# A change to a kernel

A Trainium2 kernel in Tile. Each change is traced through the code before it is run; then its result is given, and at the end why.

## The inputs

From the reference program:

~~~python
D_MODEL = 2048
BATCH = 1
SEQ = 512
DEPTH = 2
N_HEADS_MLA = 8
QK_NOPE_DIM = 128
QK_ROPE_DIM = 64
V_HEAD_DIM = 128
Q_LORA_RANK = 512
KV_LORA_RANK = 256
D_MLA = N_HEADS_MLA * V_HEAD_DIM
ROPE_THETA = 10000.0
Q_BLOCK = 128
POOL_WINDOWS = (2, 4, 8, 16)
N_POOL_GROUPS = 4
POOL_GROUP_DIM = 128
D_POOL = N_POOL_GROUPS * POOL_GROUP_DIM
N_CONV_HEADS = 4
CONV_HEAD_DIM = 128
D_CONV = N_CONV_HEADS * CONV_HEAD_DIM
CONV_WIDTH = 3
D_MIX = D_MLA + D_POOL + D_CONV
SPLIT_SIZES = (Q_LORA_RANK, KV_LORA_RANK, QK_ROPE_DIM, D_MLA, D_POOL, D_POOL, D_CONV, D_CONV, D_CONV, D_CONV)
D_IN_PROJ = sum(SPLIT_SIZES)
LN_EPS = 1e-5
RMS_EPS = 1e-6
DEEPNORM_ALPHA = (2 * DEPTH) ** 0.25
DEEPNORM_BETA = (8 * DEPTH) ** -0.25
DEPTH_2 = 1
D_MIX_2 = D_MODEL
WIDTH_A = D_MIX_2 // 2
WIDTH_B = D_MIX_2 - WIDTH_A
CHUNK = 128
HEADS_A = 8
DH_A = WIDTH_A // HEADS_A
HEADS_B = 16
DH_B = WIDTH_B // HEADS_B
EPS = 1e-6
D_IN = sum(SPLIT_SIZES_2)
_drawn_inputs = setup_inputs
def setup_inputs(seed=0):
    out = dict(first_inputs(seed))
    for name, value in second_inputs(seed + 1).items():
        if name != "x":
            out[name + "_2"] = value
    return out
def setup_inputs(seed=0):
    import zlib
    import numpy as np
    out = dict(_drawn_inputs(seed))
    spreads = {}
    factors = {'emb_ln_g': 4.664,
     'emb_ln_b': 4.542,
     'q_norm_g': 8.0,
     'kv_norm_g': 8.0,
     'pool_scale': 3.975,
     'b_out': 39.936,
     'ln_g': 3.599,
     'ln_b': 3.256,
     'b_ada_2': 15.752,
     'ln_v_b_2': 64.0,
     'norm_g_2': 2.765,
     'ln_v_g_2': 6.971,
     'b_s_2': 6.475}
    for name, (base, spread) in spreads.items():
        noise = np.random.default_rng([zlib.crc32(name.encode()), seed]).standard_normal(out[name].shape)
        drawn = base * np.exp(spread * noise) if base else spread * noise
        out[name] = __import__('jax').numpy.asarray(drawn.astype(out[name].dtype))
    for name, factor in factors.items():
        out[name] = (out[name] * factor).astype(out[name].dtype)
    return out
~~~

## The kernel

This version passes the check below. Parts that the changes do not touch are left out, as marked.

~~~python
import math
from contextlib import ExitStack
import concourse.bass as bass
import concourse.tile as tile
from concourse import mybir
from concourse.masks import make_identity
from concourse._compat import with_exitstack
F32 = mybir.dt.float32
F32R = mybir.dt.float32r
I32 = mybir.dt.int32
AF = mybir.ActivationFunctionType
ALU = mybir.AluOpType
ADD, SUB, MUL, MAX, MIN = ALU.add, ALU.subtract, ALU.mult, ALU.max, ALU.min
P = 128
S_LEN = 512
D = 2048
KD = D // P
TB = S_LEN // P
DEPTH = 2
ALPHA = (2 * DEPTH) ** 0.25
MLA_SCALE = (128 + 64) ** -0.5
NEG = -1.0e30
LN_EPS = 1e-5
RMS_EPS = 1e-6
OUT_JOINT = 2
PACE_MLA = (3.0, 2.0, 2.0)
PACE_FOX = (2.5, 1.5, 1.5)
PACE_LN = ((14.0, 4.0), (7.0, 1.5))
PACE_LN2 = ((24.0, 4.0), (14.0, 1.0))
PACE_ADA = 14.0
WINDOWS = (2, 4, 8, 16)
PTJ = 384
PTN = 4 * PTJ + P
def f32(ap):
    return ap.bitcast(F32)
@with_exitstack
def tile_model(ctx: ExitStack, tc: tile.TileContext, a: dict, out: bass.AP, stop=None):
    nc = tc.nc
    ctx.enter_context(tc.manual_schedule(engines={mybir.EngineType.PE}))
    V, S, G, T, Y = nc.vector, nc.scalar, nc.gpsimd, nc.tensor, nc.sync
    pool = ctx.enter_context(tc.tile_pool(name="sb", bufs=1))
    psum = ctx.enter_context(tc.tile_pool(name="ps", bufs=2, space=bass.MemoryType.PSUM))
    dram = ctx.enter_context(tc.tile_pool(name="dr", bufs=1, space=bass.MemoryType.DRAM))
    def sb(shape, tag, dtype=F32, bufs=1):
        return pool.tile(shape, dtype, tag=tag, name=tag, bufs=bufs)
    def ps(tag, shape=(P, 512)):
        return psum.tile(list(shape), F32, tag=tag, name=tag, bufs=2)
# ... lines 48 to 58 left out
    HI = sb([P, KD, S_LEN], "HI", F32R)
    LO = sb([P, KD, S_LEN], "LO", F32R)
    MZ = sb([P, KD, S_LEN], "MZ")
    res_d = dram.tile([S_LEN, D], F32, name="res_d")
    mod_d = dram.tile([3, D], F32, name="mod_d")
    fr_d = dram.tile([16, S_LEN], F32, name="fr_d")
    def z_block(tb):
        return MZ[:, 4 * tb:4 * tb + 4, :].rearrange("p k n -> p (k n)")
    def rows_of(tb):
        return slice(tb * P, (tb + 1) * P)
    def cols_of(nf):
        return slice(nf * 512, (nf + 1) * 512)
    def bcast(row_ap, tag, width=D, into=None):
        t = sb([P, width], tag) if into is None else into
        Y.dma_start(t, row_ap.partition_broadcast(P))
        return t
    def split(hi, lo, src):
        S.copy(hi, src)
        V.tensor_tensor(lo, src, f32(hi), op=SUB)
    def tmp(shape=(P, 512), dtype=F32):
        return sb(list(shape), "tmp", dtype, bufs=2)
    clock = [0.0]
    live = []
    class Side:
        def __init__(self, gen, delay):
            self.gen, self.due, self.done = gen, clock[0] + delay, False
        def step(self):
            d = next(self.gen, None)
            if d is None:
                self.done = True
                live.remove(self)
            else:
                self.due = clock[0] + d
    def spawn(gen, delay=0.0):
        side = Side(gen, delay)
        live.append(side)
        return side
    def tick(units=1.0):
        clock[0] += units
        for side in list(live):
            while not side.done and side.due <= clock[0]:
                side.step()
    def finish(side):
        while not side.done:
            side.step()
    raw_tags = ["wr"]
    raw_next = [0]
    def raw_tile():
        raw_next[0] += 1
        return sb([P, 1024], raw_tags[raw_next[0] % len(raw_tags)], bufs=2)
    def wslots():
        return sb([P, 512], "wh", F32R, bufs=4), sb([P, 512], "wl", F32R, bufs=4)
    def wsplit(raw, k, c):
        n = min(k, 512 // c)
        parts = []
        for k0 in range(0, k, n):
            hi, lo = wslots()
            split(hi[:, 0:n * c], lo[:, 0:n * c], raw[:, k0 * c:(k0 + n) * c])
            parts += [(hi[:, j * c:(j + 1) * c], lo[:, j * c:(j + 1) * c]) for j in range(n)]
        return parts
    def load_half(w, half, c0, width=P):
        raw = raw_tile()
        Y.dma_start(raw[:, 0:8 * width].rearrange("p (k c) -> p k c", c=width),
                    w[half * 1024:(half + 1) * 1024, c0:c0 + width].rearrange("(k p) c -> p k c", p=P))
        return raw
    def load_cols(w, c0, rev=False):
        parts = {}
        for half in ((1, 0) if rev else (0, 1)):
            p = wsplit(load_half(w, half, c0), 8, P)
            for j in range(8):
                parts[8 * half + j] = p[j]
        return parts
    def load_dest(w, c0, half, dest):
        raw = load_half(w, half, c0)
        hi, lo = dest[0][half], dest[1][half]
        for q in range(2):
            c = slice(q * 512, (q + 1) * 512)
            split(hi[:, c], lo[:, c], raw[:, c])
        return {8 * half + j: (hi[:, j * P:(j + 1) * P], lo[:, j * P:(j + 1) * P]) for j in range(8)}
    def load_stacked(w, c0, width, gap, tags):
        parts = {}
        n = gap + width
        for half in range(2):
            raw = load_half(w, half, c0, width)[:, 0:8 * width].rearrange("p (k c) -> p k c", c=width)
            t = sb([P, 1024], tags[half], F32R)
            if gap > width:
                zero = tmp([P, 512])
                V.memset(zero[:, 0:8 * n], 0.0)
                V.tensor_copy(t[:, 0:8 * n], zero[:, 0:8 * n])
            t = t[:, 0:8 * n].rearrange("p (k c) -> p k c", c=n)
            split(t[:, :, 0:width], t[:, :, gap:n], raw)
            for j in range(8):
                parts[8 * half + j] = t[:, j, :]
        return parts
    def load_rows(w, r0, c0, c=512):
        raw = raw_tile()
        Y.dma_start(raw[:, 0:2 * c].rearrange("p (k c) -> p k c", k=2),
                    w[r0:r0 + 256, c0:c0 + c].rearrange("(k p) c -> p k c", p=P))
        return wsplit(raw, 2, c)
    def mm3(dst, lh, ll, rh, rl, start, stop_):
        T.matmul(dst, lhsT=lh, rhs=rh, start=start, stop=False)
        T.matmul(dst, lhsT=lh, rhs=rl, start=False, stop=False)
        T.matmul(dst, lhsT=ll, rhs=rh, start=False, stop=stop_)
    def proj_span(acc, parts, t0, t1, rev=False, need=None):
        ks = list(range(8, 16)) + list(range(8)) if rev else list(range(KD))
        for k in ks:
            if need is not None:
                need(k)
            mm3(acc[:, t0:t1], *parts[k], HI[:, k, t0:t1], LO[:, k, t0:t1], k == ks[0], k == ks[-1])
            tick((t1 - t0) / 512)
    def stacked_span(acc, parts, t0, t1, need=None):
        for k in range(KD):
            if need is not None:
                need(k)
            m = parts[k].shape[1]
            T.matmul(acc[0:m, t0:t1], lhsT=parts[k], rhs=HI[:, k, t0:t1], start=k == 0, stop=False)
            T.matmul(acc[0:m, t0:t1], lhsT=parts[k], rhs=LO[:, k, t0:t1], start=False, stop=k == KD - 1)
            tick((t1 - t0) / 768)
    def proj(w, c0, rev=False):
        acc = ps("acc")
        proj_span(acc, load_cols(w, c0, rev), 0, S_LEN, rev)
        return acc
    def gate2(dst, acc):
        t = tmp()
        S.activation(t, acc, AF.Tanh, scale=0.5)
        V.scalar_tensor_tensor(out=dst, in0=t, scalar=1.0, in1=acc, op0=ADD, op1=MUL)
    def rsqrt(dst, src, mul, eps):
        n = dst.shape[1]
        t = sb([P, 4], "rsq", bufs=2)
        V.tensor_scalar(t[:, 0:n], in0=src, scalar1=mul, scalar2=eps, op0=MUL, op1=ADD)
        G.tensor_tensor(dst, t[:, 0:n], mhalf[:, 0:n], op=ALU.pow)
    def new_stats():
        return sb([P, 4, 6], "stats", bufs=4)
    def to_features(tbs, norm, gcol, bcol, keep, lead, pace, count):
        tok = slice(tbs[0] * P, tbs[0] * P + 256)
        for tb in tbs:
            norm(tb)
        yield lead
        for b in range(8):
            c = 2 * b
            tp = ps("pt", (P, 2, 256))
            for ci in range(2):
                for t, tb in enumerate(tbs):
                    T.transpose(tp[:, ci, t * P:(t + 1) * P], z_block(tb)[:, (c + ci) * P:(c + ci + 1) * P], ident)
            x = tmp([P, 2, 256])
            for ci in range(2):
                g, o = gcol(c + ci), bcol(c + ci)
                if b % 2:
                    S.activation(x[:, ci, :], tp[:, ci, :], AF.Identity, scale=g, bias=o)
                else:
                    V.tensor_scalar(x[:, ci, :], in0=tp[:, ci, :], scalar1=g, scalar2=o, op0=MUL, op1=ADD)
            split(HI[:, c:c + 2, tok], LO[:, c:c + 2, tok], x)
            count[0] += 1
            yield pace
        if keep:
            for tb in tbs:
                yield 8.0
                Y.dma_start(res_d[rows_of(tb), :], z_block(tb))
    def normalise(tb, stats):
        z = z_block(tb)
        mv = sb([P, 2], "mv", bufs=4)
        V.bn_aggr(mv, stats)
        rstd = sb([P, 1], "rstd", bufs=4)
        rsqrt(rstd, mv[:, 1:2], 1.0, LN_EPS)
        for nf in range(4):
            p = z[:, cols_of(nf)]
            V.tensor_scalar(p, in0=p, scalar1=mv[:, 0:1], scalar2=rstd, op0=SUB, op1=MUL)
# ... lines 226 to 240 left out
        V.reduce_sum(s1, ss, axis=mybir.AxisListType.X)
# ... lines 242 to 249 left out
    for tb in range(2):
        for h in range(2):
            c = slice(h * 1024, (h + 1) * 1024)
            Y.dma_start(z_block(tb)[:, c], a["x"][0, rows_of(tb), c])
    Y.dma_start(cst, a["consts"])
    def vectors(srcs, tag):
        vrow = tmp()
        n = 0
        for src in srcs:
            Y.dma_start(vrow[n:n + src.shape[0], 0:P], src)
            n += src.shape[0]
        vps = ps("at")
        T.transpose(vps[:, 0:n], vrow[0:n, 0:P], ident[0:n, 0:n])
        v = sb([P, n], tag)
        V.tensor_copy(v, vps[:, 0:n])
        return v
    def col(v, n):
        return lambda k: v[:, n + k:n + k + 1]
    def rows128(x):
        return x.rearrange("l (k p) -> (l k) p", p=P)
# ... lines 270 to 274 left out
    V.tensor_scalar(vec[:, 12:20], in0=vec[:, 12:20], scalar1=0.5, scalar2=None, op0=MUL)
    cond = sb([P, 16], "cond")
    S.activation(cond, vec[:, 44:60], AF.Tanh, scale=0.5)
    V.scalar_tensor_tensor(out=cond, in0=cond, scalar=1.0, in1=vec[:, 44:60], op0=ADD, op1=MUL)
    V.tensor_scalar(cond, in0=cond, scalar1=0.5, scalar2=None, op0=MUL)
    for tb in range(2, TB):
        Y.dma_start(z_block(tb), a["x"][0, rows_of(tb), :])
    def emb_norm(tb):
        st = new_stats()
        for nf in range(4):
            V.bn_stats(st[:, nf, :], z_block(tb)[:, cols_of(nf)])
        normalise(tb, st)
    half_count = [[0], [0]]
    halves = [spawn(to_features((0, 1), emb_norm, col(emb_v, 0), col(emb_v, 16), True, 100.0, 0.5, half_count[0])),
              spawn(to_features((2, 3), emb_norm, col(emb_v, 0), col(emb_v, 16), True, 5.0, 1.5, half_count[1]), 4.0)]
    halves[0].step()
    def qg(l, k):
        return vec[:, l * 4 + k:l * 4 + k + 1]
    def kvg(l, k):
        return vec[:, 8 + l * 2 + k:9 + l * 2 + k]
    def psc(l, k):
        return vec[:, 12 + l * 4 + k:13 + l * 4 + k]
    def cw(l, w, k):
        return vec[:, 20 + l * 12 + w * 4 + k:21 + l * 12 + w * 4 + k]
    rc = sb([P, 512], "rc")
    rsn = sb([P, 512], "rs")
    def rotary_tables():
        w = sb([P, 3, 528], "pt")
# ... lines 303 to 306 left out
        V.tensor_scalar(ang, in0=ang, scalar1=cst[:, 0:1], scalar2=None, op0=MUL)
# ... lines 308 to 310 left out
        c2 = math.floor((two_pi - c1) * 2.0 ** 20) / 2.0 ** 20
        c3 = two_pi - c1 - c2
        lim = 3.1415925
        for dst, quarter in ((rsn, 0.0), (rc, 0.25)):
            V.tensor_scalar(k_, in0=ang, scalar1=1.0 / two_pi, scalar2=quarter, op0=MUL, op1=ADD)
            V.tensor_scalar(k_, in0=k_, scalar1=magic, scalar2=None, op0=ADD)
            V.tensor_scalar(k_, in0=k_, scalar1=magic, scalar2=None, op0=SUB)
            V.scalar_tensor_tensor(out=r_, in0=k_, scalar=-c1, in1=ang, op0=MUL, op1=ADD)
            V.scalar_tensor_tensor(out=r_, in0=k_, scalar=-c2, in1=r_, op0=MUL, op1=ADD)
            V.scalar_tensor_tensor(out=r_, in0=k_, scalar=-c3, in1=r_, op0=MUL, op1=ADD)
            if quarter:
                V.tensor_scalar(r_, in0=r_, scalar1=math.pi / 2, scalar2=None, op0=ADD)
            V.tensor_scalar(r_, in0=r_, scalar1=lim, scalar2=-lim, op0=MIN, op1=MAX)
            S.activation(dst, r_, AF.Sin)
        V.tensor_scalar(rsn, in0=rsn, scalar1=cst[:, 1:2], scalar2=None, op0=MUL)
    def ada_steps(pace):
        w = a["w_ada_2"][0]
        for j in range(12):
            acc = sb([P, 512], "ada")
            for kk in range(8):
                t = raw_tile().rearrange("p (k c) -> p k c", k=2)
                Y.dma_start(t, w[kk * 256:(kk + 1) * 256, j * 512:(j + 1) * 512].rearrange("(k p) c -> p k c", p=P))
                for k2 in range(2):
                    k = 2 * kk + k2
                    if k == 0:
                        V.tensor_scalar(acc, in0=t[:, 0, :], scalar1=cond[:, 0:1], scalar2=None, op0=MUL)
                    else:
                        V.scalar_tensor_tensor(out=acc, in0=t[:, k2, :], scalar=cond[:, k:k + 1], in1=acc,
                                               op0=MUL, op1=ADD)
                yield pace
            row = ps("at")
            T.matmul(row[0:1, :], lhsT=ones[:, 0:1], rhs=acc, start=True, stop=True)
            rb = tmp()
            Y.dma_start(rb[0:1, :], a["b_ada_2"][:, j * 512:(j + 1) * 512])
            V.tensor_tensor(rb[0:1, :], row[0:1, :], rb[0:1, :], op=ADD)
            if 4 <= j < 8:
                ng = tmp()
                Y.dma_start(ng[0:1, :], a["norm_g_2"][:, (j - 4) * 512:(j - 3) * 512])
                V.scalar_tensor_tensor(out=rb[0:1, :], in0=rb[0:1, :], scalar=1.0, in1=ng[0:1, :],
                                       op0=ADD, op1=MUL)
            Y.dma_start(mod_d[j // 4:j // 4 + 1, (j % 4) * 512:(j % 4 + 1) * 512], rb[0:1, :])
        yield 0.0
    def softmax_block(s, n, mx, scale):
        nb = sb([P, 1], "nb", bufs=2)
        V.tensor_scalar(nb, in0=mx, scalar1=-1.0, scalar2=1.0 if scale is None else scale, op0=MUL, op1=MUL)
        sm = sb([P, 1], "sm", bufs=2)
        S.activation(s[:, 0:n], s[:, 0:n], AF.Exp, bias=nb, scale=1.0 if scale is None else scale, accum_out=sm)
        V.reciprocal(sm, sm)
        G.tensor_scalar(s[:, 0:n], in0=s[:, 0:n], scalar1=sm, scalar2=1.0, op0=MUL, op1=MUL)
    def transpose_probs(pth, s, i):
        tp = ps("pt", (P, 4, P))
        for j in range(i + 1):
            T.transpose(tp[:, j, :], s[:, j * P:(j + 1) * P], ident)
        n = (i + 1) * PTJ
        o = i * P
        hi = pth[:, o:o + n].rearrange("p (j c) -> p j c", c=PTJ)[:, :, 0:P]
        o += PTN - 2 * P
        lo = pth[:, o:o + n].rearrange("p (j c) -> p j c", c=PTJ)[:, :, 2 * P:3 * P]
        split(hi, lo, tp[:, 0:i + 1, :])
    def probs_t(pth, j):
        o = j * (PTJ + P)
        n = (TB - j) * P
        return pth[:, o:o + n], pth[:, PTN + o:PTN + o + n]
    def heads_pair(scores, values, d1, d2, dpv):
        prev = None
        pths = {}
        for b in range(9):
            if b < 8:
                h, i = divmod(b, 4)
                if i == 0:
                    pths[h] = sb([P, 2 * PTN], "pt", F32R)
                s = scores(h, i)
                yield d1
            else:
                yield d1
            if prev is not None:
                ph, pi, ps_ = prev
                transpose_probs(pths[ph], ps_, pi)
                yield d2
                if pi == 3:
                    yield dpv
                    values(ph, pths[ph])
            if b < 8:
                prev = (h, i, s)
    def rope(acc):
        x = tmp()
        t = tmp()
        S.copy(x, acc)
        for q in range(4):
            s_, d_ = slice(32 * (q ^ 1), 32 * (q ^ 1) + 32), slice(32 * q, 32 * q + 32)
            V.tensor_tensor(t[d_, :], x[s_, :], rsn[s_, :], op=MUL)
        V.tensor_tensor(x, x, rc, op=MUL)
        V.tensor_tensor(x, x, t, op=ADD)
        return x
    def token_sums(sq, dst):
        for tb in range(TB):
            T.matmul(dst[:, tb:tb + 1], lhsT=sq[:, rows_of(tb)], rhs=ones[:, 0:1], start=True, stop=True)
    def q_tail(sqa, rq):
        yield 4.0
        rp = ps("at")
        token_sums(sqa, rp)
        rsqrt(rq, rp[:, 0:4], 1.0 / 512, RMS_EPS)
        V.tensor_scalar(rq, in0=rq, scalar1=MLA_SCALE, scalar2=None, op0=MUL)
    def kv_tail(sqa, raw, kv):
        yield 4.0
        rp = ps("at")
        token_sums(sqa, rp)
        rk = sb([P, 4], "rk")
        rsqrt(rk, rp[:, 0:4], 1.0 / 256, RMS_EPS)
        dg = tmp([P, 4, P])
        for tb in range(TB):
            V.tensor_scalar(dg[:, tb, :], in0=ident, scalar1=rk[:, tb:tb + 1], scalar2=None, op0=MUL)
        yield 6.0
        rb = ps("at")
        for tb in range(TB):
            T.matmul(rb[:, rows_of(tb)], lhsT=ones, rhs=dg[:, tb, :], start=True, stop=True)
        for c in range(2):
            V.tensor_tensor(raw[:, c, :], raw[:, c, :], rb, op=MUL)
        split(kv[:, 0], kv[:, 1], raw)
    def first_tiles(loads, spans):
        accs = [ps(t) for t in ("acc", "acc", "at")]
        for (t0, t1), half in (((0, 256), 0), ((256, 512), 1)):
            def need(k, half=half):
                while half_count[half][0] < min(8, k // 2 + 3):
                    halves[half].step()
            for acc, parts, span in zip(accs, loads, spans):
                span(acc, parts, t0, t1, need=need)
        while half_count[1][0] < 8:
            halves[1].step()
        return accs
    def extra_dests():
        d1 = ([sb([P, 1024], "m1", F32R, bufs=2) for _ in range(2)], [sb([P, 1024], "m2", F32R, bufs=2) for _ in range(2)])
        t = sb([P, 2048], "l3", F32R)
        d2 = ([t[:, 0:1024], t[:, 1024:2048]], [sb([P, 1024], "kr", F32R), sb([P, 1024], "q1", F32R)])
        return d1, d2
    def mla_latents(l, loads):
        w = a["w_in"][l]
        first = first_tiles(loads, (proj_span,) * 3)
        qh = sb([P, 4, 512], "l0", F32R)
        ql = sb([P, 4, 512], "l1", F32R)
        kv = sb([P, 2, 2, 512], "l2", F32R)
        sqa = sb([P, 512], "s", bufs=2)
        for c in range(4):
            acc = first[c] if c < 3 else proj(w, c * P)
            sq = sqa if c == 0 else tmp()
            S.activation(sq, acc, AF.Square)
            S.activation(qh[:, c, :], acc, AF.Identity, scale=qg(l, c))
            V.scalar_tensor_tensor(out=ql[:, c, :], in0=acc, scalar=qg(l, c), in1=f32(qh)[:, c, :], op0=MUL, op1=SUB)
            if c:
                G.tensor_tensor(sqa, sqa, sq, op=ADD)
        rq = sb([P, 4], "rq")
        spawn(q_tail(sqa, rq))
        if l == 0:
            rotary_tables()
        raw = sb([P, 2, 512], "m1", bufs=2)
        sqa = sb([P, 512], "s", bufs=2)
        for c in range(2):
            acc = proj(w, 512 + c * P)
            sq = sqa if c == 0 else tmp()
            S.activation(sq, acc, AF.Square)
            S.activation(raw[:, c, :], acc, AF.Identity, scale=kvg(l, c))
        G.tensor_tensor(sqa, sqa, sq, op=ADD)
        spawn(kv_tail(sqa, raw, kv))
        acc = ps("acc")
        stacked_span(acc, load_stacked(w, 768, 64, 64, ("kr", "q1")), 0, S_LEN)
        r = rope(acc)
        t = tmp()
        S.copy(t[0:64, :], r[64:128, :])
        S.copy(t[64:128, :], r[0:64, :])
        V.tensor_tensor(r, r, t, op=ADD)
        kr = sb([P, 2, 512], "kr", F32R)
        split(kr[:, 0, :], kr[:, 1, :], r)
        return qh, ql, kv, kr, rq
    def mla_pair(l, p, lat, before):
        qh, ql, kv, kr, rq = lat
        w_uq, w_ukv = a["w_uq"][l], a["w_ukv"][l]
        uq = []
        for half in range(2):
            raw = raw_tile()
            dst = raw[:, 0:768].rearrange("p (k c) -> p k c", k=2)
            src = w_uq[half * 256:(half + 1) * 256, p * 384:(p + 1) * 384].rearrange("(k p) (h c) -> p k h c", p=P, h=2)
            for k in range(2):
                Y.dma_start(dst[:, k, 0:256].rearrange("p (h c) -> p h c", h=2), src[:, k, :, 0:128])
                Y.dma_start(dst[:, k, 256:384].rearrange("p (h c) -> p h c", h=2), src[:, k, :, 128:192])
            uq += wsplit(raw, 2, 384)
        def up_q(c):
            acc = ps("acc")
            for k in range(4):
                hi, lo = uq[k]
                mm3(acc, hi[:, c:c + P], lo[:, c:c + P], qh[:, k, :], ql[:, k, :], k == 0, k == 3)
                tick()
            return acc
        r = rope(up_q(256))
        q1 = sb([P, 2, 512], "q1", F32R)
        S.copy(q1[0:64, 0, :], r[0:64, :])
        V.tensor_tensor(q1[64:128, 0, :], r[0:64, :], f32(q1)[0:64, 0, :], op=SUB)
        S.copy(q1[64:128, 1, :], r[64:128, :])
        V.tensor_tensor(q1[0:64, 1, :], r[64:128, :], f32(q1)[64:128, 1, :], op=SUB)
        qn, kn = [], []
        for h in range(2):
            acc = up_q(h * P)
            t = sb([P, 2, 512], "m1", F32R, bufs=2)
            split(t[:, 0, :], t[:, 1, :], acc)
            qn.append(t)
        ukv = load_rows(w_ukv, 0, p * 512)
        for h in range(2):
            acc = ps("acc")
            for k in range(2):
                hi, lo = ukv[k]
                c = h * 256
                mm3(acc, hi[:, c:c + P], lo[:, c:c + P], kv[:, 0, k, :], kv[:, 1, k, :], k == 0, k == 1)
                tick()
            t = sb([P, 2, 512], "m2", F32R, bufs=2)
            split(t[:, 0, :], t[:, 1, :], acc)
            kn.append(t)
        if before is not None:
            finish(before)
        v = sb([P, 2, 4, 256], "l3", F32R)
        for half in range(2):
            acc = ps("acc", (P, 2, 256))
            for t2 in range(2):
                tb = 2 * half + t2
                tt = rows_of(tb)
                for k in range(2):
                    wv_h, wv_l = (x.rearrange("p (h c) -> p h c", h=2)[:, :, P:2 * P] for x in ukv[k])
                    mm3(acc[:, t2, :], kv[:, 0, k, tt], kv[:, 1, k, tt], wv_h, wv_l, k == 0, k == 1)
            split(v[:, 0, 2 * half:2 * half + 2, :], v[:, 1, 2 * half:2 * half + 2, :], acc)
        def scores(h, i):
            n = (i + 1) * P
            ii = slice(i * P, n)
            sc = ps("sc")
            lhs = ((qn[h][:, 0, ii], kn[h][:, 0, 0:n]), (qn[h][:, 0, ii], kn[h][:, 1, 0:n]),
                   (qn[h][:, 1, ii], kn[h][:, 0, 0:n]),
                   (q1[:, h, ii], kr[:, 0, 0:n]), (q1[:, h, ii], kr[:, 1, 0:n]))
            for m, (x, y) in enumerate(lhs):
# ... lines 546 to 552 left out
        def values(h, pth):
            head = 2 * p + h
            acc = ps("sc")
            for j in range(TB):
                vh = v[:, 0, j, h * P:(h + 1) * P]
                vl = v[:, 1, j, h * P:(h + 1) * P]
                mm3(acc[:, j * P:512], vh, vl, *probs_t(pth, j), j == 0, j == TB - 1)
            V.scalar_tensor_tensor(out=MZ[:, head, :], in0=acc, scalar=0.5, in1=MZ[:, head, :], op0=MUL, op1=MUL)
        return heads_pair(scores, values, *PACE_MLA)
    def pool_group(l, g):
        w = a["w_in"][l]
        win = WINDOWS[g]
        gate2(MZ[:, 8 + g, :], proj(w, 2368 + g * P))
        acc = proj(w, 1856 + g * P)
        b = sb([P, 3, 528], "pt")
        V.memset(b[:, :, 0:16], 0.0)
        S.copy(b[:, 0, 16:528], acc)
        cur, sh = 0, 1
        while sh < win:
            nx = 1 if cur != 1 else 2
            G.tensor_tensor(b[:, nx, 16:528], b[:, cur, 16:528], b[:, cur, 16 - sh:528 - sh], op=ADD)
            cur, sh = nx, 2 * sh
        sums = b[:, cur, 16:528]
        c0 = 2 + (win - 2) - int(math.log2(win)) + 1
        V.tensor_tensor(sums[:, 0:win - 1], sums[:, 0:win - 1], cst[:, c0:c0 + win - 1], op=MUL)
        V.scalar_tensor_tensor(out=sums, in0=sums, scalar=1.0 / win, in1=b[:, 0, 16:528], op0=MUL, op1=SUB)
        xs = sb([P, 2, 512], "m2", F32R, bufs=2)
        split(xs[:, 0, :], xs[:, 1, :], sums)
        raw = tmp([P, P])
        Y.dma_start(raw, a["w_pool"][l, g])
        wp = sb([P, 2, P], "q1", F32R)
        split(wp[:, 0, :], wp[:, 1, :], raw)
        def product():
            yield 16.0
            acc = ps("at")
            mm3(acc, wp[:, 0, :], wp[:, 1, :], xs[:, 0, :], xs[:, 1, :], True, True)
            m = MZ[:, 8 + g, :]
            V.scalar_tensor_tensor(out=m, in0=acc, scalar=psc(l, g), in1=m, op0=MUL, op1=MUL)
        spawn(product())
    def conv_group(l, g):
        w = a["w_in"][l]
        m = MZ[:, 12 + g, :]
        gate2(m, proj(w, 4416 + g * P))
        acc = proj(w, 3392 + g * P)
        V.scalar_tensor_tensor(out=m, in0=acc, scalar=0.5, in1=m, op0=MUL, op1=MUL)
        b = sb([P, 3, 528], "pt")
        V.memset(b[:, 1, 14:16], 0.0)
        acc = proj(w, 2880 + g * P)
        S.copy(b[:, 0, 0:512], acc)
        acc = proj(w, 3904 + g * P)
        V.tensor_tensor(b[:, 1, 16:528], acc, b[:, 0, 0:512], op=MUL)
        y = b[:, 2, 0:512]
        V.tensor_scalar(y, in0=b[:, 1, 14:526], scalar1=cw(l, 0, g), scalar2=None, op0=MUL)
        V.scalar_tensor_tensor(out=y, in0=b[:, 1, 15:527], scalar=cw(l, 1, g), in1=y, op0=MUL, op1=ADD)
        V.scalar_tensor_tensor(out=y, in0=b[:, 1, 16:528], scalar=cw(l, 2, g), in1=y, op0=MUL, op1=ADD)
        V.tensor_tensor(m, m, y, op=MUL)
    def out_proj(w, order, ready, prep, evac, done, hook):
        def to_operand(k):
            ready(k)
            split(HI[:, k, :], LO[:, k, :], MZ[:, k, :])
        for k in order[0:2]:
            to_operand(k)
        first = True
        groups = [((0, 1, 2, 3), nf) for nf in range(OUT_JOINT)]
        groups += [((0, 1), nf) for nf in range(OUT_JOINT, 4)] + [((2, 3), nf) for nf in range(OUT_JOINT, 4)]
        for gi, (tbs, nf) in enumerate(groups):
            if len(tbs) == 4:
                tags = ("acc", "acc", "at", "at") if gi % 2 == 0 else ("sc", "sc", "pt", "pt")
            else:
                tags = ("sc",) * 2 if gi == len(groups) - 1 else (("acc", "at")[gi % 2],) * 2
            accs = [ps(t) for t in tags]
            if not first:
                held = [prep(tb, nf) for tb in tbs] if len(tbs) == 2 else None
            if gi == 1:
                raw_tags[:] = ["wr", "m1"]
            if gi == len(groups) - 1:
                raw_tags[:] = ["wr"]
                hook()
            for kk in range(8):
                ks = order[2 * kk:2 * kk + 2]
                wp = load_rows(w, ks[0] * P, nf * 512)
                if first and kk < 7:
                    for k in order[2 * kk + 2:2 * kk + 4]:
                        to_operand(k)
                for k2, k in enumerate(ks):
                    for tb, acc in zip(tbs, accs):
                        tt = rows_of(tb)
                        mm3(acc, HI[:, k, tt], LO[:, k, tt], *wp[k2], kk == 0 and k2 == 0, kk == 7 and k2 == 1)
                        tick()
            if first or len(tbs) == 4:
                held = [None] * len(tbs)
            for tb, acc, r in zip(tbs, accs, held):
                evac(tb, nf, acc, prep(tb, nf) if r is None else r)
            if nf == 3:
                done(tbs)
            first = False
    for i, d in enumerate(extra_dests()):
        loads.append({})
        for half in range(2):
            loads[-1].update(load_dest(a["w_in"][0], (i + 1) * P, half, d))
    for l in range(DEPTH):
        w = a["w_in"][l]
        lat = mla_latents(l, loads)
        if l == 0:
            ada = spawn(ada_steps(PACE_ADA))
        for g in range(4):
            pool_group(l, g)
        for g in range(4):
            conv_group(l, g)
        side = None
        for p in range(4):
            att = mla_pair(l, p, lat, side)
            side = spawn(att, 4.0)
            for h in range(2):
                head = 2 * p + h
                gate2(MZ[:, head, :], proj(w, 832 + head * P, rev=head == 7))
        if l == DEPTH - 1:
            finish(ada)
        pg = a["emb_ln_g"] if l == 0 else a["ln_g"][l - 1]
        pb = a["emb_ln_b"] if l == 0 else a["ln_b"][l - 1]
        g_r = bcast(pg, "l0")
        b_r = bcast(pb, "l1")
        bo = bcast(a["b_out"][l], "l2")
        V.tensor_scalar(g_r, in0=g_r, scalar1=ALPHA, scalar2=None, op0=MUL)
        V.scalar_tensor_tensor(out=b_r, in0=b_r, scalar=ALPHA, in1=bo, op0=MUL, op1=ADD)
        if l == DEPTH - 1:
            g_b = bcast(a["ln_g"][l], "l2")
            b_b = []
            mod_v = vectors((mod_d[1:2, :].rearrange("o (k p) -> (o k) p", p=P),
                             mod_d[0:1, :].rearrange("o (k p) -> (o k) p", p=P)), "vec2")
        stats = {tb: new_stats() for tb in range(TB)}
        nxt = {}
        def ready(k):
            if k >= 6 and k < 8:
                finish(side)
        def prep(tb, nf):
            r = sb([P, 512], "s", bufs=2)
            c = cols_of(nf)
            Y.dma_start(r, res_d[rows_of(tb), c])
            G.tensor_tensor(r, r, g_r[:, c], op=MUL)
            G.tensor_tensor(r, r, b_r[:, c], op=ADD)
            return r
        def evac(tb, nf, acc, r):
            zp = MZ[:, 4 * tb + nf, :]
            V.tensor_tensor(zp, acc, r, op=ADD)
            V.bn_stats(stats[tb][:, nf, :], zp)
        def done(tbs):
            half = tbs[0] // 2
            for h in ((0, 1) if len(tbs) == 4 else (half,)):
                def norm(tb):
                    if l + 1 < DEPTH:
                        normalise(tb, stats[tb])
                    else:
                        if not b_b:
                            b_b.append(bcast(a["ln_b"][l], "l3"))
                        affine_rms(tb, stats[tb], g_b, b_b[0])
                if l + 1 < DEPTH:
                    gc, bc = col(emb_v, 32), col(emb_v, 48)
                else:
                    gc, bc = col(mod_v, 0), col(mod_v, 16)
                half_count[h] = [0]
                halves[h] = spawn(to_features((2 * h, 2 * h + 1), norm, gc, bc, l + 1 < DEPTH,
                                              *(PACE_LN if l + 1 < DEPTH else PACE_LN2)[h], half_count[h]))
                halves[h].step()
        def hook():
            if l + 1 < DEPTH:
                d1, d2 = extra_dests()
                nxt["loads"] = [{}, {}]
                def load():
                    w = a["w_in"][l + 1]
                    for i, d in enumerate((d1, d2)):
                        for half in range(2):
                            nxt["loads"][i].update(load_dest(w, (i + 1) * P, half, d))
                            yield 7.0
                spawn(load())
            else:
                d1 = ([sb([P, 1024], "m1", F32R, bufs=2) for _ in range(2)],
                      [sb([P, 1024], "m2", F32R, bufs=2) for _ in range(2)])
                w2 = a["w_in_2"][0]
                nxt["loads"] = [{}, {}]
                def load():
                    for half in range(2):
                        nxt["loads"][0].update(load_dest(w2, 2048, half, d1))
                        yield 7.0
                    nxt["loads"][1].update(load_stacked(w2, 7168, 16, 32, ("kr", "q1")))
                spawn(load())
        out_proj(a["w_out"][l], list(range(8, 16)) + list(range(8)), ready, prep, evac, done, hook)
        loads = [load_cols(a["w_in"][l + 1] if l + 1 < DEPTH else a["w_in_2"][0], 0)] + nxt["loads"]
    w = a["w_in_2"][0]
    first = first_tiles(loads, (proj_span, proj_span, stacked_span))
    def u_evac(h, acc):
        S.activation(MZ[:, h, :], acc, AF.Gelu)
    def g_evac(h, acc):
        t = tmp()
        gate2(t, acc)
        V.scalar_tensor_tensor(out=MZ[:, h, :], in0=t, scalar=0.5, in1=MZ[:, h, :], op0=MUL, op1=MUL)
    u_evac(0, first[0])
    g_evac(0, first[1])
    bf = sb([P, 1], "ss", bufs=2)
    Y.dma_start(bf[0:16, :], a["b_f_2"].rearrange("l h -> h l"))
    fz = sb([P, 512], "s", bufs=2)
    fa = sb([P, 512], "s", bufs=2)
    r16 = slice(0, 16)
    acc = first[2]
    S.copy(fa[r16, :], acc[32:48, :])
    V.scalar_tensor_tensor(out=fz[r16, :], in0=acc[r16, :], scalar=bf[r16, :], in1=fa[r16, :], op0=ADD, op1=ADD)
    V.scalar_tensor_tensor(out=fa[r16, :], in0=fz[r16, :], scalar=-1.0, in1=fz[r16, :], op0=MUL, op1=MIN)
    S.activation(fa[r16, :], fa[r16, :], AF.Exp)
    S.activation(fa[r16, :], fa[r16, :], AF.Ln, bias=1.0)
    V.scalar_tensor_tensor(out=fa[r16, :], in0=fz[r16, :], scalar=0.0, in1=fa[r16, :], op0=MIN, op1=SUB)
# ... lines 763 to 767 left out
    wt_h = sb([P, 8, P], "m1", F32R, bufs=2)
    wt_l = sb([P, 8, P], "m1", F32R, bufs=2)
# ... lines 770 to 775 left out
    def prepare():
        yield 12.0
        fps = ps("at")
        for tb in range(TB):
            T.transpose(fps[:, tb * 16:(tb + 1) * 16], fz[r16, rows_of(tb)], ident[r16, r16])
        V.tensor_copy(ft, fps[:, 0:64])
        for half in range(2):
            tp = ps("pt", (P, 4, P))
            for c in range(4):
                T.transpose(tp[:, c, :], ws[:, 4 * half + c, :], ident)
            split(wt_h[:, 4 * half:4 * half + 4, :], wt_l[:, 4 * half:4 * half + 4, :], tp)
            yield 2.0
    spawn(prepare())
    def tokens_proj(c0, nf, evac):
        accs = [ps(t) for t in (("at", "at", "sc", "sc") if nf == 0 else ("pt", "pt", "acc", "acc"))]
        for kk in range(8):
            wp = load_rows(w, kk * 256, c0 + nf * 512)
            for k2 in range(2):
                k = 2 * kk + k2
                for tb in range(TB):
                    tt = rows_of(tb)
                    mm3(accs[tb], HI[:, k, tt], LO[:, k, tt], *wp[k2], k == 0, k == KD - 1)
                    tick()
        for tb in (2, 3, 0, 1):
            evac(tb, nf, accs[tb])
    def u_gate(h):
        u_evac(h, proj(w, h * P))
        g_evac(h, proj(w, 2048 + h * P))
# ... lines 804 to 809 left out
    def va_evac(tb, nf, acc):
        S.activation(va[tb // 2][:, tb % 2, nf * 512:(nf + 1) * 512], acc, AF.Gelu)
    for nf in range(2):
        tokens_proj(1024, nf, va_evac)
    def va_norm(tb):
        x = va[tb // 2][:, tb % 2, :]
        st = sb([P, 4, 6], "stats", bufs=4)
        for nf in range(2):
            V.bn_stats(st[:, nf, :], x[:, nf * 512:(nf + 1) * 512])
        mv = sb([P, 2], "mv", bufs=4)
        V.bn_aggr(mv, st[:, 0:2, :])
        rstd = sb([P, 1], "rstd", bufs=4)
        rsqrt(rstd, mv[:, 1:2], 1.0, RMS_EPS)
        V.scalar_tensor_tensor(out=x, in0=x, scalar=mv[:, 0:1], in1=lvg[:, 0, :], op0=SUB, op1=MUL)
        V.scalar_tensor_tensor(out=x, in0=x, scalar=rstd, in1=lvg[:, 1, :], op0=MUL, op1=ADD)
    def va_norms():
        for tb in range(TB):
            va_norm(tb)
            yield 16.0
# ... lines 829 to 834 left out
            vv = sb([P, 2, 1024], "l3", F32R)
# ... lines 836 to 848 left out
    def b_gate(c):
        gate2(MZ[:, 8 + c, :], proj(w, 6144 + c * P))
# ... lines 851 to 855 left out
    def vb_evac(tb, nf, acc):
        src = acc.rearrange("p (h c) -> p h c", c=64)
        hs = slice(8 * nf, 8 * nf + 8)
        split(vb[tb][:, hs, 0:64], vb[tb][:, hs, 64:128], src)
    for nf in range(2):
        tokens_proj(5120, nf, vb_evac)
    HALF = (slice(0, 64), slice(64, 128))
    def fox_project(p):
        acc = proj(w, 3072 + p * P)
        q = sb([P, 2, 512], "m1", F32R, bufs=2)
# ... lines 866 to 870 left out
        acc = proj(w, 4096 + p * P)
# ... lines 872 to 898 left out
        def values(h, pth):
            head = 2 * p + h
            acc = ps("sc")
            for j in range(TB):
                ph, pl = probs_t(pth, j)
# ... lines 904 to 913 left out
    for p in range(8):
        finish(side)
        side = spawn(att, 4.0)
        if p < 7:
            att = fox_project(p + 1)
# ... lines 919 to 923 left out
    def prep2(tb, nf):
        r = sb([P, 512], "s", bufs=2)
        Y.dma_start(r, res_d[rows_of(tb), cols_of(nf)])
        return r
    def evac2(tb, nf, acc, r):
        c = cols_of(nf)
        zp = MZ[:, 4 * tb + nf, :]
        V.tensor_tensor(zp, acc, gate_b[:, c], op=MUL)
        V.tensor_tensor(zp, zp, r, op=ADD)
        t = tmp()
        S.activation(t, zp, AF.Square, accum_out=ssq[tb][:, nf:nf + 1])
        V.tensor_tensor(zp, zp, fin_g[:, c], op=MUL)
    def store(tbs):
        for tb in tbs:
# ... lines 938 to 941 left out
            for nf in range(4):
                zp = MZ[:, 4 * tb + nf, :]
                if (tb + nf) % 2:
                    S.activation(zp, zp, AF.Copy, scale=r)
                else:
                    V.tensor_scalar(zp, in0=zp, scalar1=r, scalar2=None, op0=MUL)
                if nf % 2:
                    Y.dma_start(out[0, rows_of(tb), (nf - 1) * 512:(nf + 1) * 512], z_block(tb)[:, (nf - 1) * 512:(nf + 1) * 512])
    def ready2(k):
        if k == 15:
            finish(side)
    out_proj(a["w_out_2"][0], list(range(16)), ready2, prep2, evac2, store, lambda: None)
_INS = ["x", "positions", "emb_ln_g", "emb_ln_b", "w_in", "q_norm_g", "kv_norm_g", "w_uq", "w_ukv", "w_pool",
        "pool_scale", "conv_w", "w_out", "b_out", "ln_g", "ln_b", "c_2", "norm_g_2", "w_ada_2", "b_ada_2", "w_in_2",
        "ln_v_g_2", "ln_v_b_2", "w_s_2", "b_s_2", "b_f_2", "w_out_2", "final_g_2"]
def _consts():
    import numpy as np
    c = np.zeros((128, 32), np.float32)
    freq = np.float32(10000.0) ** (-np.arange(32, dtype=np.float32) / np.float32(32))
    c[:, 0] = np.tile(freq, 4)
    c[:, 1] = np.tile(np.repeat(np.array([1.0, -1.0], np.float32), 32), 2)
    col = 2
    for w in (2, 4, 8, 16):
        for t in range(w - 1):
            c[:, col] = np.float32(w / (t + 1))
            col += 1
    return c
def kernel(**inputs):
    import numpy as np
    import concourse.bacc as bacc
    from concourse.bass_utils import run_bass_kernel_spmd
    nc = bacc.Bacc("TRN2", target_bir_lowering=False, num_devices=1)
    arrays, args = {}, {}
    data = {name: inputs[name] for name in _INS}
    data["consts"] = _consts()
    for name, value in data.items():
        v = np.ascontiguousarray(value)
        arrays[f"in_{name}_dram"] = v
        args[name] = nc.dram_tensor(f"in_{name}_dram", v.shape, mybir.dt.from_np(v.dtype), kind="ExternalInput").ap()
    out = nc.dram_tensor("out_0_dram", (1, S_LEN, D), F32, kind="ExternalOutput").ap()
    with tile.TileContext(nc) as tc:
        tile_model(tc, args, out)
    r = run_bass_kernel_spmd(nc, [arrays], core_ids=[0])
    return r.results[0]["out_0_dram"]
~~~

## The check

Each version is built for the chip and then run in the instruction-level simulator with its race detector on. The run must end, and the outputs must be finite and agree with the reference within bounds. A version can fail by a data race, a semaphore race, a deadlock, NaN or inf, wrong values, a read of memory that it has not written, or a refusal by the build. The simulator fills memory that was never written with NaN and refuses most reads of bytes that still belong to an earlier tile. Tile gives a tile its slot at its first write; tiles of one tag take their slots in the order in which the code first writes them, while other ready work may be reordered; a deadlock over slots is found when the kernel is built.

## Change 1, to the kernel above

~~~diff
--- before.py
+++ after.py
@@ -23,11 +23,14 @@
 LN_EPS = 1e-5
 RMS_EPS = 1e-6
 OUT_JOINT = 2
+AHEAD = 45
+AHEAD_DMA = 0
 PACE_MLA = (3.0, 2.0, 2.0)
 PACE_FOX = (2.5, 1.5, 1.5)
 PACE_LN = ((14.0, 4.0), (7.0, 1.5))
 PACE_LN2 = ((24.0, 4.0), (14.0, 1.0))
-PACE_ADA = 14.0
+PACE_ADA = 8.0
+ADA_CUT = (44, 52, 96)
 WINDOWS = (2, 4, 8, 16)
 PTJ = 384
 PTN = 4 * PTJ + P
@@ -113,13 +116,15 @@
         parts = []
         for k0 in range(0, k, n):
             hi, lo = wslots()
-            split(hi[:, 0:n * c], lo[:, 0:n * c], raw[:, k0 * c:(k0 + n) * c])
+            with tc.high_priority(offset=AHEAD):
+                split(hi[:, 0:n * c], lo[:, 0:n * c], raw[:, k0 * c:(k0 + n) * c])
             parts += [(hi[:, j * c:(j + 1) * c], lo[:, j * c:(j + 1) * c]) for j in range(n)]
         return parts
     def load_half(w, half, c0, width=P):
-        raw = raw_tile()
-        Y.dma_start(raw[:, 0:8 * width].rearrange("p (k c) -> p k c", c=width),
-                    w[half * 1024:(half + 1) * 1024, c0:c0 + width].rearrange("(k p) c -> p k c", p=P))
+        with tc.high_priority(offset=AHEAD_DMA):
+            raw = raw_tile()
+            Y.dma_start(raw[:, 0:8 * width].rearrange("p (k c) -> p k c", c=width),
+                        w[half * 1024:(half + 1) * 1024, c0:c0 + width].rearrange("(k p) c -> p k c", p=P))
         return raw
     def load_cols(w, c0, rev=False):
         parts = {}
@@ -151,9 +156,10 @@
                 parts[8 * half + j] = t[:, j, :]
         return parts
     def load_rows(w, r0, c0, c=512):
-        raw = raw_tile()
-        Y.dma_start(raw[:, 0:2 * c].rearrange("p (k c) -> p k c", k=2),
-                    w[r0:r0 + 256, c0:c0 + c].rearrange("(k p) c -> p k c", p=P))
+        with tc.high_priority(offset=AHEAD_DMA):
+            raw = raw_tile()
+            Y.dma_start(raw[:, 0:2 * c].rearrange("p (k c) -> p k c", k=2),
+                        w[r0:r0 + 256, c0:c0 + c].rearrange("(k p) c -> p k c", p=P))
         return wsplit(raw, 2, c)
     def mm3(dst, lh, ll, rh, rl, start, stop_):
         T.matmul(dst, lhsT=lh, rhs=rh, start=start, stop=False)
@@ -323,21 +329,33 @@
             V.tensor_scalar(r_, in0=r_, scalar1=lim, scalar2=-lim, op0=MIN, op1=MAX)
             S.activation(dst, r_, AF.Sin)
         V.tensor_scalar(rsn, in0=rsn, scalar1=cst[:, 1:2], scalar2=None, op0=MUL)
-    def ada_steps(pace):
+    ada_acc = [None]
+    def ada_steps(first, last, pace):
         w = a["w_ada_2"][0]
-        for j in range(12):
-            acc = sb([P, 512], "ada")
-            for kk in range(8):
-                t = raw_tile().rearrange("p (k c) -> p k c", k=2)
-                Y.dma_start(t, w[kk * 256:(kk + 1) * 256, j * 512:(j + 1) * 512].rearrange("(k p) c -> p k c", p=P))
-                for k2 in range(2):
-                    k = 2 * kk + k2
-                    if k == 0:
-                        V.tensor_scalar(acc, in0=t[:, 0, :], scalar1=cond[:, 0:1], scalar2=None, op0=MUL)
-                    else:
-                        V.scalar_tensor_tensor(out=acc, in0=t[:, k2, :], scalar=cond[:, k:k + 1], in1=acc,
-                                               op0=MUL, op1=ADD)
-                yield pace
+        buf = sb([P, 2, 2, 512], "l3")
+        def load(s):
+            j, kk = divmod(s, 8)
+            Y.dma_start(buf[:, s % 2], w[kk * 256:(kk + 1) * 256, j * 512:(j + 1) * 512].rearrange("(k p) c -> p k c", p=P))
+        for s in range(first, min(first + 2, last)):
+            load(s)
+        yield pace
+        for s in range(first, last):
+            j, kk = divmod(s, 8)
+            if kk == 0:
+                ada_acc[0] = sb([P, 512], "ada")
+            acc = ada_acc[0]
+            for k2 in range(2):
+                k = 2 * kk + k2
+                t = buf[:, s % 2, k2, :]
+                if k == 0:
+                    V.tensor_scalar(acc, in0=t, scalar1=cond[:, 0:1], scalar2=None, op0=MUL)
+                else:
+                    V.scalar_tensor_tensor(out=acc, in0=t, scalar=cond[:, k:k + 1], in1=acc, op0=MUL, op1=ADD)
+            if s + 2 < last:
+                load(s + 2)
+            yield pace
+            if kk < 7:
+                continue
             row = ps("at")
             T.matmul(row[0:1, :], lhsT=ones[:, 0:1], rhs=acc, start=True, stop=True)
             rb = tmp()
@@ -349,7 +367,6 @@
                 V.scalar_tensor_tensor(out=rb[0:1, :], in0=rb[0:1, :], scalar=1.0, in1=ng[0:1, :],
                                        op0=ADD, op1=MUL)
             Y.dma_start(mod_d[j // 4:j // 4 + 1, (j % 4) * 512:(j % 4 + 1) * 512], rb[0:1, :])
-        yield 0.0
     def softmax_block(s, n, mx, scale):
         nb = sb([P, 1], "nb", bufs=2)
         V.tensor_scalar(nb, in0=mx, scalar1=-1.0, scalar2=1.0 if scale is None else scale, op0=MUL, op1=MUL)
@@ -397,9 +414,9 @@
         t = tmp()
         S.copy(x, acc)
         for q in range(4):
-            s_, d_ = slice(32 * (q ^ 1), 32 * (q ^ 1) + 32), slice(32 * q, 32 * q + 32)
-            V.tensor_tensor(t[d_, :], x[s_, :], rsn[s_, :], op=MUL)
+            S.dma_start(t[32 * q:32 * q + 32, :], x[32 * (q ^ 1):32 * (q ^ 1) + 32, :])
         V.tensor_tensor(x, x, rc, op=MUL)
+        V.tensor_tensor(t, t, rsn, op=MUL)
         V.tensor_tensor(x, x, t, op=ADD)
         return x
     def token_sums(sq, dst):
@@ -493,8 +510,12 @@
                 Y.dma_start(dst[:, k, 0:256].rearrange("p (h c) -> p h c", h=2), src[:, k, :, 0:128])
                 Y.dma_start(dst[:, k, 256:384].rearrange("p (h c) -> p h c", h=2), src[:, k, :, 128:192])
             uq += wsplit(raw, 2, 384)
+        turn = [0]
+        def bank(shape=(P, 512)):
+            turn[0] += 1
+            return ps(("at", "acc")[turn[0] % 2], shape)
         def up_q(c):
-            acc = ps("acc")
+            acc = bank()
             for k in range(4):
                 hi, lo = uq[k]
                 mm3(acc, hi[:, c:c + P], lo[:, c:c + P], qh[:, k, :], ql[:, k, :], k == 0, k == 3)
@@ -514,7 +535,7 @@
             qn.append(t)
         ukv = load_rows(w_ukv, 0, p * 512)
         for h in range(2):
-            acc = ps("acc")
+            acc = bank()
             for k in range(2):
                 hi, lo = ukv[k]
                 c = h * 256
@@ -527,7 +548,7 @@
             finish(before)
         v = sb([P, 2, 4, 256], "l3", F32R)
         for half in range(2):
-            acc = ps("acc", (P, 2, 256))
+            acc = bank((P, 2, 256))
             for t2 in range(2):
                 tb = 2 * half + t2
                 tt = rows_of(tb)
@@ -653,12 +674,12 @@
     for l in range(DEPTH):
         w = a["w_in"][l]
         lat = mla_latents(l, loads)
-        if l == 0:
-            ada = spawn(ada_steps(PACE_ADA))
+        ada = spawn(ada_steps(0, ADA_CUT[0], PACE_ADA) if l == 0 else ada_steps(ADA_CUT[1], ADA_CUT[2], PACE_ADA))
         for g in range(4):
             pool_group(l, g)
         for g in range(4):
             conv_group(l, g)
+        finish(ada)
         side = None
         for p in range(4):
             att = mla_pair(l, p, lat, side)
@@ -666,8 +687,6 @@
             for h in range(2):
                 head = 2 * p + h
                 gate2(MZ[:, head, :], proj(w, 832 + head * P, rev=head == 7))
-        if l == DEPTH - 1:
-            finish(ada)
         pg = a["emb_ln_g"] if l == 0 else a["ln_g"][l - 1]
         pb = a["emb_ln_b"] if l == 0 else a["ln_b"][l - 1]
         g_r = bcast(pg, "l0")
@@ -736,6 +755,8 @@
                         yield 7.0
                     nxt["loads"][1].update(load_stacked(w2, 7168, 16, 32, ("kr", "q1")))
                 spawn(load())
+        if l == 0:
+            spawn(ada_steps(ADA_CUT[0], ADA_CUT[1], PACE_ADA), 140.0)
         out_proj(a["w_out"][l], list(range(8, 16)) + list(range(8)), ready, prep, evac, done, hook)
         loads = [load_cols(a["w_in"][l + 1] if l + 1 < DEPTH else a["w_in_2"][0], 0)] + nxt["loads"]
     w = a["w_in_2"][0]
@@ -959,7 +980,7 @@
     c = np.zeros((128, 32), np.float32)
     freq = np.float32(10000.0) ** (-np.arange(32, dtype=np.float32) / np.float32(32))
     c[:, 0] = np.tile(freq, 4)
-    c[:, 1] = np.tile(np.repeat(np.array([1.0, -1.0], np.float32), 32), 2)
+    c[:, 1] = np.tile(np.repeat(np.array([-1.0, 1.0], np.float32), 32), 2)
     col = 2
     for w in (2, 4, 8, 16):
         for t in range(w - 1):
~~~

### Trace

1. The diff, hunk by hunk.
- Constants: `AHEAD`, `AHEAD_DMA`, `PACE_ADA` 14 to 8, new `ADA_CUT = (44, 52, 96)`.
- `wsplit`, `load_half`, `load_rows`: wrapped in `tc.high_priority`; tags "wh", "wl", "wr".
- `ada_steps(first, last, pace)`: resumable by step; loads go to a two-half buffer of tag "l3" in place of raw tiles; the accumulator "ada" is kept in `ada_acc[0]`; the row still goes to PSUM tag "at".
- `rope`: four `S.dma_start` swap the quarters, then one full multiply by `rsn`.
- `mla_pair`: `bank()` alternates PSUM tags "acc" and "at".
- Main loop: ada segments in both layers, `finish(ada)` after the conv groups, and a third segment spawned before layer 0's `out_proj` with delay 140.
- `_consts`: the sign column is flipped.

2. Priorities. The wrappers change neither operand nor tag. Tiles of one tag still get their first write in code order, so "wh" and "wl" rotate as before. No failing line appears here.

3. `rope` and the sign. Old: `t[d_] = x[s_] * rsn[s_]` with signs (+1, -1), so t rows 0:32 receive x[32:64] times -sin. New: t[0:32] = x[32:64] by DMA, then times rsn[0:32], whose sign is now -1. For rows 32:64: old x[0:32] times +sin, new the same with sign +1. `freq` is tiled by 32, so the angle of a row and its partner is equal. Values are unchanged. The DMA reads `x` before `V.tensor_tensor(x, x, rc, ...)` overwrites it, and Tile orders that write after the reads. SBUF to SBUF from the ScalarE queue is an ordinary DMA, and all 128 rows of `t` are written (q = 0 to 3) before the multiply. This closes on those lines.

4. `ada_steps` indices. Segment 0..44: s=0,1 loaded; s=0 reads `buf[:, 0]` and then loads s=2 into the same half, write after read. s=42 and 43 load nothing, since `s + 2 < last` fails. s=43 is j=5, kk=3. The next segment begins with s=44, j=5, kk=4, which takes `ada_acc[0]` from before. It ends at s=51, j=6, kk=3; the last begins at 52, j=6, kk=4. The chunk starts s=0, 8, ..., 88 each fall within a segment and create the accumulator at kk=0. Nothing is skipped or counted twice. Tag "ada" has one slot; j's row matmul reads it before j+1's first write. The sums are right.

5. Tag "l3" lifetimes. In layer 0, `extra_dests` places weights there, read by `first_tiles`; ada is spawned after `mla_latents`. `finish(ada)` stands before the first `mla_pair`, whose `v` is the next "l3". In `out_proj` of layer 0, `finish(side)` runs at k=6, which is index 14 of the order, so during kk=6 of group 0; the last reads of `v` are emitted before tick 64. The third segment allocates at tick 140. The hook's `extra_dests` comes at the last group. Does the third segment read "l3" that late? It loads at 140 and consumes s=44..51 at 148, 156, ..., 204. The last group begins at 64+64+32+32+32 = 224. So "l3" is free in time; that suspicion closes on 204 < 224.

6. `bank()` in `mla_pair`. Each bank has one open group at a time, so at most one "at" slot is open while a tick runs side work. A `product` or tail asking for "at" can take the other slot, whose earlier user waits on no later matmul. `first_tiles` also holds just one "at". In layers 0 and 1, ada rows fall among pool and conv groups, whose `proj` uses "acc". `finish(ada)` runs between groups with none open. These uses cause no cycle.

7. The third segment's row in `out_proj`. Which PSUM slots are held when it is emitted? `spawn(ada_steps(44, 52, 8.0), 140.0)` is due at C+140, where C is the clock before `out_proj`. Ticks inside come only from `mm3(...)` followed by `tick()`: groups 0 and 1 take 8 x 2 x 4 = 64 each; groups 2 to 5 take 8 x 2 x 2 = 32 each. Ranges: group 2 is 128 to 160, group 3 is 160 to 192, group 4 is 192 to 224.
Resumes: 140 (loads 44 and 45), 148 (s=44), 156 (s=45), 164 (s=46), 172 (s=47, kk=7, then `yield pace`). At 180 it resumes, `if kk < 7: continue` is false, and it runs `row = ps("at")` with `T.matmul(row[0:1, :], ...)`.

8. The tags at tick 180. Group 3 is `((0, 1), 3)`, gi=3, two token blocks: `(("acc", "at")[gi % 2],) * 2` gives ("at", "at"). `ps` has `bufs=2`, so both "at" slots belong to `accs` of group 3. They were first written at kk=0 (tick 160). At tick 180, 20 of the 32 mm3 are emitted, through kk=4; the stop comes at kk=7. The release of either slot needs `evac`, which reads `acc` only after those last matmuls.

9. Can PE run the later matmuls first? `tc.manual_schedule(engines={mybir.EngineType.PE})` names PE as the engine whose order is the code's, and the Trainium skill's TensorE page adds that MATMULs start and complete in program order in the queue. The row matmul precedes kk=5..7 of group 3 in that stream. It needs an "at" slot; the slot needs the evac; the evac needs kk=7; kk=7 stands behind the row matmul. That is a cycle.

10. Does the count agree with the passing version? There ada steps at 1 + 14n after its spawn, with rows at 1+112(j+1). Pool and conv give 128+256 = 384 ticks, and four pairs give 4 x (12+4+32) = 192, so `out_proj` starts at 576. Rows at 673 and 785 are offsets 97 (group 1, tags "sc" and "pt") and 209 (group 4, tag "acc"). Row 561 precedes `out_proj`. None meets a group that holds both "at" slots, so the passing code agrees with the count. The new offset 180 lies 20 ticks into group 3 with 12 to spare, so float rounding of the clock does not move it out.

11. Remaining places. The unseen parts of `scores` cannot tick, since a tick inside a step whose `due` has passed would re-enter the running generator. The `mod_d` rows are all stored before layer 1's `vectors` reads them, since `finish(ada)` of layer 1 precedes it. `to_features` in group 3 uses "pt", not "at".

12. Weighing. Values, indices and the "l3" slot hold. The one fault found is the ada row of j=5, which asks for a third "at" tile while group 3 holds both and PE order places its matmul ahead of their completion. The cycle does not depend on a schedule other than PE's fixed order. The forecast is a deadlock over slots, found when the kernel is built.

Verdict before the run: it deadlocks (chance of passing: 6 in 100).

### Result

The version deadlocked.

~~~text
DeadlockException: Deadlock detected!
Tile pt_7598 (needed by I-7599, InstMemset from kernel.py::589) is waiting for a slot of tag 'pt' (without tag= or offset=, a tile's tag is its name) of pool 'sb' (bufs=1); all of that tag's slots are held by pt_7416.
Tile ada_5926 (needed by I-5927, InstTensorScalarPtr from kernel.py::351) is waiting for a slot of tag 'ada' (without tag= or offset=, a tile's tag is its name) of pool 'sb' (bufs=1); all of that tag's slots are held by ada_2757.
Tile s_6025 (needed by I-6026, InstDMACopy from kernel.py::710) is waiting for a slot of tag 's' (without tag= or offset=, a tile's tag is its name) of pool 'sb' (bufs=2); all of that tag's slots are held by s_5793, s_5797.
Tile at_5917 (needed by I-5918, InstMatmult from kernel.py::360) is waiting for a slot of tag 'at' (without tag= or offset=, a tile's tag is its name) of pool 'ps' (bufs=2); all of that tag's slots are held by at_5791, at_5792.
Tile wr_6103 (needed by I-6104, InstDMACopy from kernel.py::161) is waiting for a slot of tag 'wr' (without tag= or offset=, a tile's tag is its name) of pool 'sb' (bufs=2); all of that tag's slots are held by wr_5977, wr_6057.
Tile wh_5979 (needed by I-5981, InstTensorCopy from kernel.py::79) is waiting for a slot of tag 'wh' (without tag= or offset=, a tile's tag is its name) of pool 'sb' (bufs=4); all of that tag's slots are held by wh_5932, wh_5936, wh_5954, wh_5958.
Tile m1_6135 (needed by I-6136, InstDMACopy from kernel.py::161) is waiting for a slot of tag 'm1' (without tag= or offset=, a tile's tag is its name) of pool 'sb' (bufs=2); all of that tag's slots are held by m1_6033, m1_6079.
If the tiles on a line above must be live at the same time, raise bufs= for their tag or give some of them another tag.
  line 1003, in kernel: with tile.TileContext(nc) as tc:
~~~

## Trying a fix

Steps 7 to 9 found this. at_5917, wanted by the matmul at line 360, is the j=5 row at offset 180; at_5791 and at_5792 are group 3's accumulators. The row has to fall where "at" is free, while "l3" is still clear of the hook's tiles.

~~~diff
--- before.py
+++ after.py
@@ -757,5 +757,5 @@
                 spawn(load())
         if l == 0:
-            spawn(ada_steps(ADA_CUT[0], ADA_CUT[1], PACE_ADA), 140.0)
+            spawn(ada_steps(ADA_CUT[0], ADA_CUT[1], PACE_ADA), 104.0)
         out_proj(a["w_out"][l], list(range(8, 16)) + list(range(8)), ready, prep, evac, done, hook)
         loads = [load_cols(a["w_in"][l + 1] if l + 1 < DEPTH else a["w_in_2"][0], 0)] + nxt["loads"]
~~~

With delay 104 the row comes at 144, inside group 2 (128 to 160), whose accumulators are both "acc"; group 0's "at" tiles have been evacuated by then. The buffer is taken after v's last emitted read, before 64, and last read at 168, before the hook at 224. Group 3 then waits only for the row's evacuation. The remaining risk is a second fault in the new rope, the priorities or a left-out line, which the deadlock hid. Chance of passing: 87 in 100.

The patched version passed the check.

The pass confirms that the row at 144 meets no group holding both "at" slots, and that "l3" is clear in time. The patched version was not run on a chip. The patch removes the cycle by moving the row to a tick at which "at" is free, and keeps the rest of the change. "Group 3 then waits only for the row's evacuation" is too narrow: `*wp[k2]` makes its matmuls wait for weights as well. No run tested the `rope` or priority hunks alone.

## Why change 1 failed

A tile's slot comes free only after its last reader, so with PE in code order (`manual_schedule(engines={mybir.EngineType.PE})`) a matmul that needs a slot of a tag must not stand before matmuls that the holders of all that tag's slots still need before they can be released. Before the change the rows fell at offsets 97 and 209 of `out_proj`, in groups tagged "sc" and "pt" or "acc". Timing alone protected them, as it does in the patched version.

On a chip. The build stops while the instructions are being ordered, so no program exists and nothing reaches a chip.

The trace in hindsight. The forecast of a deadlock was right, and by the true cause. Steps 7 to 9 decided it and hold; the recounts of 204, 224 and 576 agree.

Step 11 is false in "`to_features` in group 3 uses "pt"": `if nf == 3: done(tbs)` spawns layer 0's first one only after group 3's evacuations, so none runs in that group.

Step 11 also argues about unseen parts of `scores`, and step 3's angle argument leans on the partly omitted `rotary_tables`. The patched version keeps the `rope`, "l3" and `bank()` changes, so the doubts of steps 3 to 6 close as far as this check reaches.

To carry over. When side work that takes a PSUM slot is moved or re-paced among matmul groups whose PE order is fixed, compute the tick at which its matmul lands and check that at least one slot of that tag is free then, or comes free without any matmul that stands later in PE's order.
